# A change to a kernel

A Trainium2 kernel in raw Bass. Each change is traced through the code before it is run; then its result is given, and at the end why.

## The inputs

From the reference program:

~~~python
D_MODEL = 1024
BATCH = 1
SEQ = 1024
DEPTH = 1
SSM_WIDTH = 512
SSM_GROUP = 16
SSM_GROUPS = SSM_WIDTH // SSM_GROUP
SSM_STATE = 64
STEP_MIN = 0.001
STEP_MAX = 0.1
RET_HEADS = 4
RET_DK = 128
RET_DV = 256
RET_QK_WIDTH = RET_HEADS * RET_DK
RET_V_WIDTH = RET_HEADS * RET_DV
RET_CHUNK = 128
ROPE_BASE = 10000.0
D_FF = 4 * D_MODEL
EPS = 1e-6
IN_WIDTH = SSM_WIDTH + 2 * RET_QK_WIDTH + 2 * RET_V_WIDTH + 2 * D_MODEL
IN_SPLITS = (
    SSM_WIDTH,
    SSM_WIDTH + RET_QK_WIDTH,
    SSM_WIDTH + 2 * RET_QK_WIDTH,
    SSM_WIDTH + 2 * RET_QK_WIDTH + RET_V_WIDTH,
    SSM_WIDTH + 2 * RET_QK_WIDTH + 2 * RET_V_WIDTH,
    SSM_WIDTH + 2 * RET_QK_WIDTH + 2 * RET_V_WIDTH + D_MODEL,
)
kernel_name = "hybrid_s5_retention_gated_trunk"
_drawn_inputs = setup_inputs
def setup_inputs(seed: int = 0) -> dict:
    key = jax.random.key(seed)
    ks = jax.random.split(key, 24)
    f32 = jnp.float32
    nrm = lambda k, shape, scale: jax.random.normal(k, shape, f32) * scale
    G, P, C = SSM_GROUPS, SSM_STATE, SSM_GROUP
    x = jax.random.normal(ks[0], (BATCH, SEQ, D_MODEL), f32)
    w_in = nrm(ks[1], (DEPTH, D_MODEL, IN_WIDTH), D_MODEL ** -0.5)
    lam_re = -0.5 + nrm(ks[2], (DEPTH, G, P), 0.01)
    lam_im = math.pi * jnp.broadcast_to(jnp.arange(P, dtype=f32), (DEPTH, G, P)) + nrm(ks[3], (DEPTH, G, P), 0.01)
    b_re = nrm(ks[4], (DEPTH, G, P, C), (2.0 * C) ** -0.5)
    b_im = nrm(ks[5], (DEPTH, G, P, C), (2.0 * C) ** -0.5)
    c_re = nrm(ks[6], (DEPTH, G, C, P), (2.0 * P) ** -0.5)
    c_im = nrm(ks[7], (DEPTH, G, C, P), (2.0 * P) ** -0.5)
    d_skip = nrm(ks[8], (DEPTH, SSM_WIDTH), 1.0)
    log_step = jax.random.uniform(ks[9], (DEPTH, G), f32, math.log(STEP_MIN), math.log(STEP_MAX))
    w_glu = nrm(ks[10], (DEPTH, SSM_WIDTH, SSM_WIDTH), SSM_WIDTH ** -0.5)
    b_glu = nrm(ks[11], (DEPTH, SSM_WIDTH), 0.01)
    w_proj_ssm = nrm(ks[12], (DEPTH, SSM_WIDTH, D_MODEL), SSM_WIDTH ** -0.5)
    w_proj_ret = nrm(ks[13], (DEPTH, RET_V_WIDTH, D_MODEL), RET_V_WIDTH ** -0.5)
    w_out = nrm(ks[14], (DEPTH, D_MODEL, D_MODEL), D_MODEL ** -0.5)
    norm_mix = 1.0 + nrm(ks[15], (DEPTH, D_MODEL), 0.02)
    norm_mlp = 1.0 + nrm(ks[16], (DEPTH, D_MODEL), 0.02)
    w_up = nrm(ks[17], (DEPTH, D_MODEL, D_FF), D_MODEL ** -0.5)
    w_down = nrm(ks[18], (DEPTH, D_FF, D_MODEL), D_FF ** -0.5)
    norm_final = 1.0 + nrm(ks[19], (D_MODEL,), 0.02)
    return {"x": x, "w_in": w_in, "lam_re": lam_re, "lam_im": lam_im,
            "b_re": b_re, "b_im": b_im, "c_re": c_re, "c_im": c_im,
            "d_skip": d_skip, "log_step": log_step, "w_glu": w_glu, "b_glu": b_glu,
            "w_proj_ssm": w_proj_ssm, "w_proj_ret": w_proj_ret, "w_out": w_out,
            "norm_mix": norm_mix, "norm_mlp": norm_mlp, "w_up": w_up, "w_down": w_down,
            "norm_final": norm_final}
def setup_inputs(seed=0):
    import zlib
    import numpy as np
    out = dict(_drawn_inputs(seed))
    spreads = {}
    factors = {'lam_re': 64.0,
     'lam_im': 37.744,
     'b_re': 52.496,
     'b_im': 53.168,
     'c_re': 53.048,
     'c_im': 53.04,
     'log_step': 38.336,
     'b_glu': 45.957,
     'norm_mix': 3.938,
     'norm_mlp': 3.286,
     'norm_final': 8.182}
    for name, (base, spread) in spreads.items():
        noise = np.random.default_rng([zlib.crc32(name.encode()), seed]).standard_normal(out[name].shape)
        drawn = base * np.exp(spread * noise) if base else spread * noise
        out[name] = __import__('jax').numpy.asarray(drawn.astype(out[name].dtype))
    for name, factor in factors.items():
        out[name] = (out[name] * factor).astype(out[name].dtype)
    return out
~~~

## The kernel

This version passes the check below. Parts that the changes do not touch are left out, as marked.

~~~python
from contextlib import ExitStack
import concourse.bass as bass
from concourse import mybir
F32 = mybir.dt.float32
F32R = mybir.dt.float32r
BF16 = mybir.dt.bfloat16
I32 = mybir.dt.int32
ALU = mybir.AluOpType
ACT = mybir.ActivationFunctionType
P = 128
SEQ = 1024
D = 1024
KT = D // P
NCH = SEQ // P
HALF = 512
# ... lines 16 to 18 left out
N_PLAIN = 2
N_WIN = N_FB - N_PLAIN
FT = FB // P
KH = KT // 2
SSM = 512
GROUPS, STATE, CH = 32, 64, 16
T = P // CH
NT = SEQ // T
MT = SSM // P
PAIRS = GROUPS // 2
QP = PAIRS // MT
GB = 2 * QP
HEADS, DK, DV = 4, 128, 256
EPS = 1e-6
# ... lines 33 to 38 left out
LD_U, LD_GATE, LD_GLU, LD_PA, LD_RET, LD_PB, LD_OUT, LD_MLP = 0, 4, 20, 22, 26, 50, 58, 66
GR_U, GR_GATE, GR_GLU, GR_PA, GR_RET, GR_PB, GR_OUT, GR_MLP = 0, 1, 5, 6, 8, 16, 18, 20
OUT_U, OUT_GATE, OUT_GLU, OUT_PA, OUT_RET, OUT_PB, OUT_OUT, OUT_MLP = 0, 8, 40, 48, 64, 128, 144, 160
PLAIN_OUT = 20
OUT_WIN = OUT_MLP + PLAIN_OUT * N_PLAIN
SP_Z, SP_Y, SP_YA, SP_YB, SP_M, SP_Z2, SP_HID = 0, 16, 20, 28, 36, 52, 68
# ... lines 45 to 47 left out
STEPS_FIRST, STEPS_MID, STEPS_LAST = (2, 3, 7), (1, 2, 5), (0, 1, 4)
LN2 = (0.693359375, -2.12194440e-4)
MAGIC = 12582912.0
ROOT_BITS = 1597463007.0 - 2.0 ** 22 - 2.0 ** 30
# ... lines 52 to 66 left out
class Chain:
    def __init__(self, eng, sem):
        self.eng, self.sem, self.n, self.off, self.mark = eng, sem, 0, 0, 0
    def link(self, ins):
        self.n += 1
        ins.then_inc(self.sem, 1)
# ... lines 73 to 79 left out
def build(nc, t):
    with ExitStack() as ctx:
        def sb(name, shape, dt=F32, where=ctx):
            return where.enter_context(nc.sbuf_tensor(name, shape, dt))
# ... lines 84 to 89 stand in the diff
        with ExitStack() as r:
            w_hi = sb("w_hi", [P, 2, KT, HALF], F32R, r)
            w_lo = sb("w_lo", [P, 2, KT, HALF], F32R, r)
        with ExitStack() as r:
# ... lines 94 to 102 left out
            with ExitStack() as q:
                s3_hi = sb("s3_hi", [P, KH, HALF], F32R, q)
                s3_lo = sb("s3_lo", [P, KH, HALF], F32R, q)
                s2_hi = sb("s2_hi", [P, KH, HALF], F32R, q)
                s2_lo = sb("s2_lo", [P, KH, HALF], F32R, q)
                s4_hi = sb("s4_hi", [P, KH, HALF], F32R, q)
                s4_lo = sb("s4_lo", [P, KH, HALF], F32R, q)
            s_part = sb("s_part", [P, KH, HALF], F32, r)
            s3_sum = sb("s3_sum", [P, KH, HALF], F32, r)
# ... lines 112 to 114 left out
            s2_sum = sb("s2_sum", [P, KH, HALF], F32, r)
            s1_sum = sb("s1_sum", [P, KH, HALF], F32, r)
            s4_sum = sb("s4_sum", [P, KH, HALF], F32, r)
        ctx.enter_context(nc.sbuf_tensor("region0", [P, 4 * KT * HALF], F32))
        with ExitStack() as r:
            z_hi = sb("z_hi", [P, KT, SEQ], F32R, r)
            z_lo = sb("z_lo", [P, KT, SEQ], F32R, r)
# ... lines 122 to 129 left out
        ctx.enter_context(nc.sbuf_tensor("region1", [P, 2 * KT * SEQ], F32))
# ... lines 131 to 140 left out
        spin = sb("spin", [P, 2, PAIRS], F32, ph)
        skip_glu = sb("skip_glu", [P, 2, MT], F32, ph)
        dskip, bglu = skip_glu[:, 0, :], skip_glu[:, 1, :]
        with ExitStack() as r:
            x_in = sb("x_in", [P, NCH, D], F32, r)
        with ExitStack() as r:
            u_all = sb("u_all", [P, MT, T, NT], F32, r)
# ... lines 148 to 154 stand in the diff
            ss1 = sb("ss1", [P, NCH], F32, r)
            rs1 = sb("rs1", [P, NCH], F32, r)
            x_junk = sb("x_junk", [P, D], BF16, r)
            prm = sb("prm", [P, P], F32, r)
# ... lines 159 to 208 left out
        with ExitStack() as r:
# ... lines 210 to 219 left out
            with ExitStack() as q:
                sb("tmp_first", [P, 2, HALF], F32, q)
                h_junk = sb("h_junk", [P, D], BF16, q)
        acc = ctx.enter_context(nc.psum_tensor("acc", [P, 4, HALF], F32))
        aux = ctx.enter_context(nc.psum_tensor("aux", [P, 4, HALF], F32))
        u_dram = nc.dram_tensor("u_dram", (MT, P, T, NT), F32, kind="Internal").ap()
        y_dram = nc.dram_tensor("y_dram", (MT, P, T, NT), F32, kind="Internal").ap()
        gate_dram = nc.dram_tensor("gate_dram", (2 * KT, P, SEQ), F32, kind="Internal").ap()
# ... lines 228 to 234 stand in the diff
        ls_wide = sem("ls_wide")
        prm_turned = sem("prm_turned")
# ... lines 237 to 246 left out
        hi_done = sem("hi_done")
# ... lines 248 to 250 left out
        lo_done = sem("lo_done")
        chain_v = sem("chain_v")
        tick_pool = sem("tick_pool")
        tick_act = sem("tick_act")
# ... lines 255 to 261 stand in the diff
        ct_turned = sem("ct_turned")
        ct_ready = sem("ct_ready")
# ... lines 264 to 271 left out
        scanned = sem("scanned")
# ... lines 273 to 306 left out
        s_done = sem("s_done")
# ... lines 308 to 326 left out
        def _(sp):
            def load(n, src, k=2, waits=None):
                s = n % 2 if waits is None else waits[1]
                if waits is not None:
                    sp.wait_ge(w_ready, waits[0])
                elif n >= 2:
# ... lines 333 to 342 stand in the diff
            load(0, w_in[:, 0:2, 0:HALF])
            sp.dma_start(ls_raw[STATE:STATE + PAIRS, 0:2], t["log_step"].rearrange("a (q e) -> (a q) e", e=2),
                         allow_slow_non_contiguous=True).then_inc(ls_in, 16)
            for i, name in enumerate(("lam_re", "lam_im")):
                sp.dma_start(prm[i * PAIRS:(i + 1) * PAIRS, :], t[name][0].rearrange("(q e) p -> q (e p)", e=2))\
                  .then_inc(lam_in, 16)
            for i, name in enumerate(("d_skip", "b_glu")):
                r0 = 2 * PAIRS + i * MT
                sp.dma_start(prm[r0:r0 + MT, :], t[name].rearrange("a (m p) -> (a m) p", p=P)).then_inc(lam_in, 16)
            sp.dma_start(x_in[:, 4, :], x_rows[:, 4, :]).then_inc(x_ready[4], 16)
# ... lines 353 to 358 stand in the diff
                    sp.dma_start(c_raw[:, ri, :, gp * STATE:(gp + 1) * STATE],
                                 t[name][0].rearrange("(m g) c p -> (g c) m p", m=MT)).then_inc(par_in, 16)
# ... lines 361 to 368 stand in the diff
                    load(n, w_in[:, 4 * (i % 2):4 * (i % 2) + 4,
                                 bass.ds(b * HALF + (COL_GATE + i // 2 * (HALF // 2)), HALF // 2)],
                         k=4, waits=(b * 4 + (n - 1), n % 2))
            w_glu = t["w_glu"][0].rearrange("(k p) c -> p k c", p=P)
            for i in range(2):
                load(LD_GLU + i, w_glu[:, 2 * i:2 * i + 2, :])
# ... lines 375 to 378 left out
            with sp.Fori(0, HEADS) as h:
# ... lines 380 to 383 left out
                for i in range(4):
                    n = LD_RET + 2 + i
                    sp.wait_ge(w_ready, h * 6 + (n - 1))
# ... lines 387 to 408 left out
            def load_block(g, first):
                for i in range(2):
                    if first:
                        sp.wait_ge(second_ready, 3 + i)
                    else:
                        sp.wait_ge(dn_ready, g * 2 + (i - 1))
                    sp.dma_start(stage[:, i, :].rearrange("p (k c) -> p k c", k=KH),
                                 w_up[:, KH * i:KH * i + KH, bass.ds(g * FB + N_PLAIN * FB, FB)]).then_inc(raw[i], 16)
                for j in range(2):
                    sp.wait_ge(t_ready, g * 7 + (4 if j == 0 else 7))
# ... lines 419 to 424 left out
            sp.wait_ge(dn_ready, 2 * N_WIN)
            nfin = t["norm_final"]
            sp.dma_start(nf, bass.AP(tensor=nfin.tensor, offset=0, ap=[[0, P], [1, D]])).then_inc(nf_in, 16)
            for p, c in enumerate(DOWN_ORDER[:-1]):
                sp.wait_ge(f_scaled, p + 1)
                sp.dma_start(out_rows[:, c, :], h_res[:, c, :]).then_inc(stored, 16)
            sp.wait_ge(f_done, 1)
            sp.dma_start(out_rows[:, DOWN_ORDER[-1], 0:HALF], h_res[:, DOWN_ORDER[-1], 0:HALF]).then_inc(stored, 16)
# ... lines 433 to 475 stand in the diff
                for i in range(2):
                    n = LD_PA + 2 * j + i
                    regular(n, GR_PA + j, i, n // 2, OUT_GLU + 8 * j)
            with pool.Fori(0, HEADS) as h:
# ... lines 480 to 490 stand in the diff
                cast(raw[n % 2], 16 * (g_slot + i // 2 + 1), n % 2, GR_PB % 2, 2 * i, freed=OUT_PB - 8 if i == 0 else None)
            pool.wait_ge(lo_done, SP_YB + KT)
            for base, gr in ((LD_PB, GR_PB), (LD_OUT, GR_OUT)):
                for j in range(1 if base == LD_PB else 0, 2):
                    for i in range(4):
                        n = base + 4 * j + i
                        regular(n, gr + j, i, g_slot + (n - LD_PB) // 2, OUT_PB + 8 * (gr + j - GR_PB) - 8)
            def plain_split(n, dst_hi, dst_lo, done):
                s = n % 2
                pool.wait_ge(raw[s], 16 * (g_slot + (n - LD_PB) // 2 + 1))
                nc.gpsimd.tensor_copy(dst_hi, stage[:, s, :]).then_inc(hi_pool, 1)
                pool.wait_ge(hi_pool, done)
# ... lines 503 to 506 left out
            pool.wait_ge(out_ready, OUT_MLP - 8)
# ... lines 508 to 514 left out
            def win_block(g, first):
# ... lines 516 to 518 left out
                seen = g_slot + (LD_MLP - LD_PB) // 2 + 2 * N_PLAIN
                def piece(i, src):
                    slot = i % 3
# ... lines 522 to 559 left out
        def _(pe):
# ... lines 561 to 566 left out
            def features(n, slot, units, col, a_hi, a_lo, half, w_wait=None):
                if n >= 4:
                    wait_bank(n)
                for k in range(units):
                    if w_wait is not None and k % 2 == 0:
                        pe.wait_ge(w_ready, w_wait + k // 2)
                    mm = three(acc[:, n % 4, :], w_hi[:, slot, k, col:col + P], w_lo[:, slot, k, col:col + P],
                               a_hi[:, k, half * HALF:(half + 1) * HALF], a_lo[:, k, half * HALF:(half + 1) * HALF],
# ... lines 575 to 586 stand in the diff
                        mm = three(acc[:, (n0 + m) % 4, :], w_hi[:, slot, k, m * P:(m + 1) * P],
                                   w_lo[:, slot, k, m * P:(m + 1) * P], a_hi[:, k, half * HALF:(half + 1) * HALF],
# ... lines 589 to 599 stand in the diff
                for b in range(2):
# ... lines 601 to 609 stand in the diff
                        if c < 4:
                            mm = nc.tensor.matmul(out, x, diag[:, c, :], start=True, stop=True)
# ... lines 612 to 617 stand in the diff
                    for m in range(MT):
# ... lines 619 to 634 stand in the diff
                features(OUT_U + MT + m, GR_U % 2, KT, m * P, z_hi, z_lo, 1)
                if m == 0:
                    turn_c()
            def batch(b, steps):
                def gate(o):
                    d, half = o // 2, o % 2
                    n = OUT_GATE + o
                    slot = (GR_GATE + o // 4) % 2
# ... lines 643 to 714 left out
            for j in range(2):
                for half in range(2):
                    for d in range(4):
# ... lines 718 to 720 left out
                        features(n, (GR_PA + j) % 2, MT, d * P, y_hi, y_lo, half,
                                 w_wait=LD_PA + 2 * j + 1 if half == 0 and d == 0 else None)
# ... lines 723 to 828 left out
            for j in range(2):
                for d in range(4):
                    for half in range(2):
# ... lines 832 to 834 left out
                        slot = (GR_PB + j) % 2
# ... lines 836 to 843 left out
            def turn_z2(c):
                pe.wait_ge(z2_scaled, c + 1)
                for b in range(2):
                    n = 2 * c + b
                    if n >= 4:
                        pe.wait_ge(lo_done, SP_Z2 + n - 3)
                    for q in range(4):
                        k = 4 * b + q
                        mm = nc.tensor.transpose(aux[:, n % 4, q * P:(q + 1) * P], zb[:, c % 2, k * P:(k + 1) * P],
                                                 ident[:])
                    mm.then_inc(z2_turned, 1)
            for j in range(2):
                for c in range(NCH):
                    n = OUT_OUT + 8 * j + c
                    slot = (GR_OUT + j) % 2
# ... lines 859 to 869 left out
            def down_tile(n0, i, p, c, j, h0, waits):
                pe.wait_ge(out_free, n0 + (i - 3))
                if j == 0 and p % 4 == 0:
                    pe.wait_ge(lo_done, h0 + 2 + p // 2)
# ... lines 874 to 880 left out
            def down(n0, h0, waits, order):
                for j in range(2):
                    for p, c in enumerate(order):
                        down_tile(n0, 8 * j + p, p, c, j, h0, waits)
            def down_rows(n0, h0, waits, order):
                for p, c in enumerate(order):
                    for j in range(2):
                        down_tile(n0, 2 * p + j, p, c, j, h0, waits)
            def plain_block(f):
                n0 = OUT_MLP + PLAIN_OUT * f
                if f == 0:
                    pe.wait_ge(lo_done, SP_Z2 + 8)
# ... lines 893 to 900 stand in the diff
                        for k in range(KT):
# ... lines 902 to 906 left out
                            mm = three(acc[:, n % 4, :], pw_hi[:, k, q * P:(q + 1) * P],
# ... lines 908 to 910 left out
                down(n0 + 4, SP_HID + 4 * f, [(w_ready, LD_MLP + 3 + j) if f == 0 else (second_ready, 3 + j) for j in range(2)], range(NCH))
            def win_block(g, first, last=False):
                a = {"A11": (m_hi[:, 0:KH, 0:HALF], m_lo[:, 0:KH, 0:HALF]),
                     "A12": (m_hi[:, KH:KT, 0:HALF], m_lo[:, KH:KT, 0:HALF]),
# ... lines 915 to 926 stand in the diff
                        pe.wait_ge(taken, g * 7 + (i - 4))
                    for k in range(KH):
                        mm = three(aux[:, i % 4, :], t_hi[:, i % 3, k, :], t_lo[:, i % 3, k, :],
# ... lines 930 to 939 left out
        @block.scalar
# ... lines 941 to 946 stand in the diff
                    act.wait_ge(ss_done, c)
                nc.scalar.activation(x_junk[:], x_in[:, c, :], ACT.Square, accum_out=ss1[:, c:c + 1])\
                  .then_inc(ss_done, 1)
            def hi_z(c):
# ... lines 951 to 981 stand in the diff
            nc.scalar.activation(coef[:, 2, :], aux[:, 3, 40:40 + PAIRS], ACT.Copy).then_inc(prm_ready, 1)
            square_x(6)
            square_x(7)
            for c in range(4, NCH):
                hi_z(c)
            def take_ct():
                act.wait_ge(ct_turned, 1)
                for ri, dst in enumerate((ctr, cti)):
                    for gp in range(2):
                        rows = slice(gp * STATE, (gp + 1) * STATE)
                        src = aux[rows, ri, :].rearrange("p (m q e c) -> p m q e c", q=QP, e=2, c=CH)[:, :, :, gp, :]
                        ins = nc.scalar.activation(dst[rows, :, :].rearrange("p (m q) c -> p m q c", m=MT), src, ACT.Copy)
                        ins.then_inc(ct_ready, 1) if ri == 1 and gp == 1 else None
            for n in range(8):
                half, m = n // MT, n % MT
                act.wait_ge(out_ready, OUT_U + n + 1)
# ... lines 998 to 1012 left out
            def batch(b, steps):
                def gate(o):
# ... lines 1015 to 1018 left out
                    nc.scalar.activation(gate_t[:, o % 2, :], acc[:, o % 4, :], ACT.Sigmoid).then_inc(out_free, 1)
# ... lines 1020 to 1022 left out
                def store_y():
                    act.wait_ge(y_prod, b + 1)
                    nc.scalar.activation(y_blk[:].rearrange("p (q e) s -> p e q s", e=2),
                                         aux[:, 2:4, :].rearrange("p e (q s) -> p e q s", q=QP), ACT.Copy)\
                      .then_inc(y_copied, 1)
                    act.wait_ge(y_copied, b + 1)
                    for j in range(T):
# ... lines 1030 to 1035 stand in the diff
                        act.wait_ge(kern, b + 1)
                        nc.scalar.activation(abt[:].rearrange("p r q s -> p r (q s)"), aux[:, 0:2, :], ACT.Copy)\
                          .then_inc(ab_ready, 1)
                        nc.scalar.activation(toep[0:CH, :, :].rearrange("p (b g) s -> p b (g s)", b=2),
                                             aux[0:CH, 2:4, :], ACT.Copy).then_inc(kern_ready, 1)
# ... lines 1041 to 1046 left out
                    if o == steps[2]:
# ... lines 1048 to 1053 left out
                        act.dma_start(y_ch[:],
                                      y_dram[bass.ds(b, 1)].rearrange("a p j n -> (a p) (j n)")).then_inc(y_back, 16)
                        if steps is not STEPS_LAST:
                            load_u(b + 1)
            def gelu_sigmoid(b):
                act.wait_ge(gelu_arg, b + 1)
                nc.scalar.activation(tb[:], ta[:], ACT.Sigmoid, scale=1.5957691216057308).then_inc(gelu_sig, 1)
            load_u(0)
            batch(0, STEPS_FIRST)
# ... lines 1063 to 1069 stand in the diff
            hi_split(y_hi[:, MT - 1, :], y_raw[:, MT - 1, :])
            for half in range(2):
# ... lines 1072 to 1315 left out
        def _(dve):
# ... lines 1317 to 1321 left out
            def weight_lo(n, slot, u0, done):
                dve.wait_ge(hi_pool, done)
# ... lines 1324 to 1326 left out
            def rstd(dst, a, width, done=None):
# ... lines 1328 to 1332 left out
                for step in range(3):
                    to = dst if step == 2 else y
                    if w == 1:
                        link(V.tensor_scalar(y2, y, y, m, ALU.mult, ALU.mult))
                        ins = V.tensor_scalar(to, y2, 1.5, y, ALU.add, ALU.mult)
                    else:
                        link(V.tensor_tensor(y2, y, y, ALU.mult))
                        link(V.tensor_tensor(y2, y2, m, ALU.mult))
                        ins = V.scalar_tensor_tensor(out=to, in0=y2, scalar=1.5, in1=y, op0=ALU.add, op1=ALU.mult)
                    if step == 2 and done is not None:
                        ins.then_inc(done, 1)
# ... lines 1344 to 1356 stand in the diff
            def root_x(c):
                dve.wait_ge(ss_done, c + 1)
                rstd(rs1[:, c:c + 1], ss1[:, c:c + 1], D, x_rooted)
            def root_rows(p, n, told):
                dve.wait_ge(ss_done, p + n)
# ... lines 1362 to 1364 left out
                for i in rows:
                    ins = V.tensor_scalar(m[i], a[i], -0.5 / D, -0.5 * EPS, ALU.mult, ALU.add)
                link(ins)
                for i in rows:
                    ins = V.tensor_scalar(bits[i], m[i].bitcast(I32), 1, None, ALU.arith_shift_right)
                link(ins)
                for i in rows:
                    ins = V.tensor_scalar(y[i].bitcast(I32), bits[i], -1.0, ROOT_BITS, ALU.mult, ALU.add)
                link(ins)
                for step in range(3):
                    for i in rows:
                        ins = V.tensor_scalar(y2[i], y[i], y[i], m[i], ALU.mult, ALU.mult)
                    link(ins)
                    for i in rows:
                        ins = V.tensor_scalar(r[i] if step == 2 else y[i], y2[i], 1.5, y[i], ALU.add, ALU.mult)
                        if step == 2 and told:
                            ins.then_inc(x_rooted, 1)
                    if step < 2 or not told:
                        link(ins)
            root_x(0)
            dve.wait_ge(x_rooted, 1)
            root_x(1)
            dve.wait_ge(x_rooted, 2)
# ... lines 1388 to 1398 stand in the diff
                    slot_of[name] = len(slot_of)
                return coef[:, slot_of[name], :]
            def ts(dst, src, s1, s2, o1, o2=None):
                if o2 is None:
# ... lines 1403 to 1432 left out
            stt(ex, ex, 1.0, ibits[:, 0, :].bitcast(F32), ALU.add, ALU.mult)
# ... lines 1434 to 1441 stand in the diff
            ts(sk, ang, 1.0 / big, MAGIC, ALU.mult, ALU.add)
# ... lines 1443 to 1451 left out
            stt(th, sk, -b4[3], th, ALU.mult, ALU.add)
            V.tensor_scalar(ek1, ek1, MAGIC, None, ALU.subtract)
# ... lines 1454 to 1461 stand in the diff
            V.tensor_tensor(ek1, ek, ek1, ALU.subtract)
            stt(th, sk, -h4[0], th, ALU.mult, ALU.add)
# ... lines 1464 to 1870 left out
            def lo_s1(u):
                s_lo(5 + u, m_lo[:, 2 * u:2 * u + 2, HALF:SEQ], raw_pair(s1_sum, u), m_hi[:, 2 * u:2 * u + 2, HALF:SEQ])
            def lo_s(n, hi, lo, src, u):
                s_lo(n, lo[:, 2 * u:2 * u + 2, :], raw_pair(src, u), hi[:, 2 * u:2 * u + 2, :])
# ... lines 1875 to 1883 left out
            def plain_block(f):
                n0 = OUT_MLP + PLAIN_OUT * f
                dve.wait_ge(out_free, n0)
                for n in range(4):
                    q, half = n % FT, n // FT
                    hs = slice(half * HALF, (half + 1) * HALF)
                    dve.wait_ge(out_free, n0 + n + 1)
# ... lines 1891 to 1903 left out
                for j, p in down(n0 + 4, range(NCH)):
# ... lines 1905 to 1909 left out
                    if f == 0 and (j, p) == (1, 3):
# ... lines 1911 to 1924 stand in the diff
                                hi.rearrange("p k c -> p (k c)").bitcast(F32), ALU.subtract).then_inc(second_ready, 1)
            def dw_lo_part(g, j):
                dve.wait_ge(dw_cast, g * 2 + (1 + j))
                V.tensor_tensor(dw_lo[:, j, :, :].rearrange("p k c -> p (k c)"), stage[:, j, :],
                                dw_hi[:, j, :, :].rearrange("p k c -> p (k c)").bitcast(F32), ALU.subtract)\
                 .then_inc(dn_ready, 1)
            def win_block(g, last):
                h0, n0 = g * 4 + 4 * N_PLAIN, g * 7
                x, u, w, v = [tmp[:, i, :] for i in range(3)] + [c_tmp[:]]
                def add(dst, src, bank):
                    V.tensor_tensor(dst, src, aux[:, bank, :], ALU.add).then_inc(taken, 1)
                def square(c, n):
                    dve.wait_ge(taken, n0 + n)
# ... lines 1938 to 1944 left out
                dve.wait_ge(prod, n0 + 2)
# ... lines 1946 to 1991 left out
            def pair_rstd(p):
# ... lines 1993 to 2002 left out
                for step in range(3):
# ... lines 2004 to 2006 left out
                    ins = V.tensor_scalar(d1 if step == 2 else y1, t1, 1.5, y1, ALU.add, ALU.mult)
# ... lines 2008 to 2041 left out
~~~

## The check

Each version is built for the chip and then run in the instruction-level simulator with its race detector on. The run must end, and the outputs must be finite and agree with the reference within bounds. A version can fail by a data race, a semaphore race, a deadlock, NaN or inf, wrong values, a read of memory that it has not written, or a refusal by the build. The simulator fills memory that was never written with NaN and refuses most reads of bytes that still belong to an earlier tile.

## Change 1, to the kernel above

~~~diff
--- before.py
+++ after.py
@@ -84,6 +84,7 @@
         def sem(name):
             return ctx.enter_context(nc.semaphore(name))
         ident = sb("ident", [P, P])
+        nm = sb("nm", [P, KT])
         rs_bits = sb("rs_bits", [P, 4], I32)
         rs_tmp = sb("rs_tmp", [P, 4, 4])
         stage = sb("stage", [P, 2, 2 * HALF])
@@ -148,7 +149,8 @@
         y_raw = sb("y_raw", [P, MT, SEQ], F32, ph)
         with ExitStack() as r:
             sb("x_upper", [P, NCH // 2, D], F32, r)
-            nmix = sb("nmix", [P, D], F32, r)
+            nm_raw = sb("nm_raw", [KT, P], F32, r)
+            sb("n_pad", [P, D - P], F32, r)
             sb("z_pad", [P, D], F32, r)
             c_raw = sb("c_raw", [P, 2, MT, P], F32, r)
             b_raw = sb("b_raw", [P, 2, PAIRS, CH], F32, r)
@@ -228,7 +230,10 @@
         ma_dram = nc.dram_tensor("ma_dram", (KT, P, SEQ), F32, kind="Internal").ap()
         out_rows = t["out"][0].rearrange("(c p) d -> p c d", p=P)
         x_rows = t["x"][0].rearrange("(c p) d -> p c d", p=P)
-        const_in = sem("const_in")
+        nm_in = sem("nm_in")
+        nm_turned = sem("nm_turned")
+        nm_ready = sem("nm_ready")
+        weighed = sem("weighed")
         ident_in = sem("ident_in")
         lam_in = sem("lam_in")
         ls_in = sem("ls_in")
@@ -255,7 +260,6 @@
         ss_done = sem("ss_done")
         x_scaled = sem("x_scaled")
         x_rooted = sem("x_rooted")
-        x_weighted = sem("x_weighted")
         diag_ready = sem("diag_ready")
         z_turned = sem("z_turned")
         u_out = sem("u_out")
@@ -333,10 +337,7 @@
                     sp.wait_ge(w_ready, n - 1)
                 sp.dma_start(stage[:, s, :].rearrange("p (k c) -> p k c", k=k), src).then_inc(raw[s], 16)
             w_in = t["w_in"][0].rearrange("(k p) c -> p k c", p=P)
-            nmix_row = t["norm_mix"]
             sp.dma_start(x_in[:, 0, :], x_rows[:, 0, :]).then_inc(x_ready[0], 16)
-            sp.dma_start(ident[:], t["ident"]).then_inc(ident_in, 16)
-            sp.dma_start(nmix[:], bass.AP(tensor=nmix_row.tensor, offset=0, ap=[[0, P], [1, D]])).then_inc(const_in, 16)
             sp.dma_start(x_in[:, 1, :], x_rows[:, 1, :]).then_inc(x_ready[1], 16)
             for c in range(2, 4):
                 sp.dma_start(x_in[:, c, :], x_rows[:, c, :]).then_inc(x_ready[c], 16)
@@ -353,6 +354,7 @@
             load(1, w_in[:, 2:4, 0:HALF])
             for c in range(5, NCH):
                 sp.dma_start(x_in[:, c, :], x_rows[:, c, :]).then_inc(x_ready[c], 16)
+            load(2, w_in[:, 4:6, 0:HALF])
             halves = [slice(gp * STATE, (gp + 1) * STATE) for gp in range(2)]
             for gp, rows in enumerate(halves):
                 for ri, name in enumerate(("c_re", "c_im")):
@@ -361,8 +363,7 @@
                 for ri, name in enumerate(("b_re", "b_im")):
                     sp.dma_start(b_raw[rows, ri, :, :], t[name][0, gp::2, :, :].rearrange("g p c -> p g c"))\
                       .then_inc(par_in, 16)
-            for i in range(2, 4):
-                load(i, w_in[:, 2 * i:2 * i + 2, 0:HALF])
+            load(3, w_in[:, 6:8, 0:HALF])
             with sp.Fori(0, MT) as b:
                 for i in range(4):
                     n = LD_GATE + i
@@ -433,43 +434,50 @@
             sp.wait_ge(stored, 16 * (NCH + 1))
         @block.gpsimd
         def _(pool):
-            def split(ready, count, s, slot, u0, n_done, freed=None, quiet=None):
+            def weigh(s, k0, k, done):
+                w = stage[:, s, :].rearrange("p (k c) -> p k c", k=k)
+                for i in range(k):
+                    ins = nc.gpsimd.tensor_scalar(w[:, i, :], w[:, i, :], nm[:, k0 + i:k0 + i + 1], None, ALU.mult)
+                ins.then_inc(weighed, 1)
+                pool.wait_ge(weighed, done)
+            def split(ready, count, s, slot, u0, n_done, freed=None, norm=None):
                 if freed is not None:
                     pool.wait_ge(out_ready, freed)
                 pool.wait_ge(ready, count)
                 if not isinstance(n_done, int):
                     pool.sem_inc(tick_pool, 1)
+                if norm is not None:
+                    weigh(s, *norm)
                 dst_hi = w_hi[:, slot, u0:u0 + 2, :].rearrange("p k c -> p (k c)")
                 dst_lo = w_lo[:, slot, u0:u0 + 2, :].rearrange("p k c -> p (k c)")
                 nc.gpsimd.tensor_copy(dst_hi, stage[:, s, :]).then_inc(hi_pool, 1)
                 pool.wait_ge(hi_pool, n_done)
-                if quiet is not None:
-                    pool.wait_ge(x_scaled, quiet)
                 nc.gpsimd.tensor_tensor(dst_lo, stage[:, s, :], dst_hi.bitcast(F32), ALU.subtract)\
                   .then_inc(w_ready, 1)
-            def cast(ready, count, s, slot, u0, freed=None):
+            def cast(ready, count, s, slot, u0, freed=None, norm=None):
                 if freed is not None:
                     pool.wait_ge(out_ready, freed)
                 pool.wait_ge(ready, count)
                 pool.sem_inc(tick_pool, 1)
+                if norm is not None:
+                    weigh(s, *norm)
+                    pool.sem_inc(tick_pool, 1)
                 dst_hi = w_hi[:, slot, u0:u0 + 2, :].rearrange("p k c -> p (k c)")
                 nc.gpsimd.tensor_copy(dst_hi, stage[:, s, :]).then_inc(hi_pool, 1)
-            def regular(n, gr, i, seen, freed, quiet=None):
+            def regular(n, gr, i, seen, freed, norm=None):
                 split(raw[n % 2], 16 * (seen + 1), n % 2, gr % 2, 2 * i, n + 1, freed=freed if i == 0 else None,
-                      quiet=quiet)
-            pool.wait_ge(const_in, 16)
-            for c in range(4):
-                pool.wait_ge(ss_done, c + 1)
-                nc.gpsimd.tensor_tensor(x_in[:, c, :], x_in[:, c, :], nmix[:], ALU.mult).then_inc(x_weighted, 1)
+                      norm=norm)
+            pool.wait_ge(nm_ready, 1)
             for i in range(4):
-                regular(LD_U + i, GR_U, i, i // 2, None)
+                regular(LD_U + i, GR_U, i, i // 2, None, norm=(2 * i, 2, i + 1))
             with pool.Fori(0, MT) as b:
                 for i in range(4):
                     n = LD_GATE + i
                     freed = b * 8 + (OUT_GATE - 4 if i < 2 else OUT_GATE)
                     cast(raw[n % 2], b * 32 + 16 * (n // 2 + 1), n % 2, (GR_GATE + i // 2) % 2, 2 * (i % 2),
-                         freed=freed if i % 2 == 0 else None)
+                         freed=freed if i % 2 == 0 else None, norm=(4 * (i % 2), 4, b * 4 + (n + 1)))
             pool.wait_ge(w_ready, LD_GLU)
+            pool.wait_ge(scanned, MT)
             for i in range(2):
                 regular(LD_GLU + i, GR_GLU, i, (LD_GLU + i) // 2, OUT_GLU - 4)
             for j in range(2):
@@ -480,11 +488,13 @@
                 for i in range(2):
                     n = LD_RET + i
                     cast(raw[n % 2], h * 16 + 16 * (LD_RET // 2 + 1), n % 2, GR_RET % 2, 2 * i,
-                         freed=h * 16 + (OUT_RET - 8) if i == 0 else None)
+                         freed=h * 16 + (OUT_RET - 8) if i == 0 else None,
+                         norm=(4 * i, 4, h * 6 + (n + 1 - (LD_RET - LD_GLU))))
                 for i in range(4):
                     n = LD_RET + 2 + i
                     cast(raw_qkv[n % 2], h * 96 + 48 * (i // 2 + 1), n % 2, (GR_RET + 1) % 2, 2 * i,
-                         freed=h * 16 + OUT_RET if i == 0 else None)
+                         freed=h * 16 + OUT_RET if i == 0 else None,
+                         norm=(2 * i, 2, h * 6 + (n + 1 - (LD_RET - LD_GLU))))
             g_slot = LD_RET // 2 + HEADS
             for i in range(4):
                 n = LD_PB + i
@@ -575,12 +585,14 @@
                                k == 0, k == units - 1)
                 mm.then_inc(out_ready, 1)
                 return mm
-            def quad(n0, slot, units, a_hi, a_lo, half, w_wait, a_wait=None, hooks={}):
+            def quad(n0, slot, units, a_hi, a_lo, half, w_wait, a_wait=None, hooks={}, last_lo=None):
                 for k in range(units):
                     if k % 2 == 0:
                         pe.wait_ge(w_ready, w_wait + k // 2)
                     if a_wait is not None:
                         pe.wait_ge(lo_done, a_wait + k)
+                    if last_lo is not None and k == 4:
+                        pe.wait_ge(lo_done, last_lo)
                     for m in range(4):
                         if k == 0 and n0 >= 4:
                             wait_bank(n0 + m)
@@ -589,11 +601,12 @@
                                    a_lo[:, k, half * HALF:(half + 1) * HALF], k == 0, k == units - 1)
                         if k == units - 1:
                             mm.then_inc(out_ready, 1)
+                    if last_lo is not None and k == 1:
+                        turn_prm()
                     for c in hooks.get(k, ()):
                         turn_x(c)
             def turn_x(c):
                 if c < 4:
-                    pe.wait_ge(x_weighted, c + 1)
                     pe.wait_ge(diag_ready, c + 1)
                 else:
                     pe.wait_ge(x_scaled, c - 3)
@@ -601,9 +614,11 @@
                     n = 2 * c + b
                     if n >= 8:
                         pe.wait_ge(lo_done, SP_Z + n - 3)
+                    if n == 4:
+                        pe.wait_ge(nm_ready, 1)
                     if n == 11:
                         pe.wait_ge(prm_ready, 1)
-                    bank = acc if c in (2, 3) else aux
+                    bank = acc if c < 2 else aux
                     for q in range(4):
                         k = 4 * b + q
                         out, x = bank[:, n % 4, q * P:(q + 1) * P], x_in[:, c, k * P:(k + 1) * P]
@@ -612,6 +627,13 @@
                         else:
                             mm = nc.tensor.transpose(out, x, ident[:])
                     mm.then_inc(z_turned, 1)
+            def turn_prm():
+                pe.wait_ge(lam_in, 16 * 4)
+                pe.wait_ge(ls_wide, 1)
+                pe.wait_ge(lo_done, SP_Z + 8)
+                nc.tensor.transpose(aux[:, 3, 0:40], prm[0:40, :], ident[0:40, 0:40])
+                nc.tensor.transpose(aux[:, 3, 40:40 + PAIRS], prm[STATE:STATE + PAIRS, :],
+                                    ident[STATE:STATE + PAIRS, STATE:STATE + PAIRS]).then_inc(prm_turned, 1)
             def turn_c():
                 pe.wait_ge(par_in, 16 * 8)
                 for ri in range(2):
@@ -619,16 +641,13 @@
                         mm = nc.tensor.transpose(aux[:, ri, m * P:(m + 1) * P], c_raw[:, ri, m, :], ident[:])
                 mm.then_inc(ct_turned, 1)
             pe.wait_ge(ident_in, 16)
+            pe.wait_ge(nm_in, 16)
+            nc.tensor.transpose(aux[:, 0, 0:KT], nm_raw[:], ident[0:KT, 0:KT]).then_inc(nm_turned, 1)
             for c in range(4):
                 turn_x(c)
-            pe.wait_ge(lam_in, 16 * 4)
-            pe.wait_ge(ls_wide, 1)
-            pe.wait_ge(lo_done, SP_Z + 4)
-            nc.tensor.transpose(aux[:, 3, 0:40], prm[0:40, :], ident[0:40, 0:40])
-            nc.tensor.transpose(aux[:, 3, 40:40 + PAIRS], prm[STATE:STATE + PAIRS, :],
-                                ident[STATE:STATE + PAIRS, STATE:STATE + PAIRS]).then_inc(prm_turned, 1)
-            pe.wait_ge(lo_done, SP_Z + 8)
-            quad(OUT_U, GR_U % 2, KT, z_hi, z_lo, 0, LD_U + 1, hooks={1: (4,), 2: (5,), 4: (6,), 5: (7,)})
+            pe.wait_ge(lo_done, SP_Z + 7)
+            quad(OUT_U, GR_U % 2, KT, z_hi, z_lo, 0, LD_U + 1, hooks={2: (4,), 3: (5,), 4: (6,), 5: (7,)},
+                 last_lo=SP_Z + 8)
             for m in range(MT):
                 if m == 0:
                     pe.wait_ge(lo_done, SP_Z + 16)
@@ -893,8 +912,9 @@
                 for half in range(2):
                     for q in range(FT):
                         n = n0 + FT * half + q
-                        if f == 0 and n in (OUT_MLP + 1, OUT_MLP + 2):
-                            turn_z2(NCH - 3 + n - OUT_MLP)
+                        if f == 0 and n == OUT_MLP + 1:
+                            turn_z2(NCH - 2)
+                            turn_z2(NCH - 1)
                         if f == 0 and half == 1 and q == 0:
                             pe.wait_ge(lo_done, SP_Z2 + 16)
                         pe.wait_ge(out_free, n - 3)
@@ -915,12 +935,12 @@
                      "A22": (m_hi[:, KH:KT, HALF:SEQ], m_lo[:, KH:KT, HALF:SEQ]),
                      "S1": (m_hi[:, 0:KH, HALF:SEQ], m_lo[:, 0:KH, HALF:SEQ]),
                      "S2": (s2_hi, s2_lo), "S3": (s3_hi, s3_lo), "S4": (s4_hi, s4_lo)}
-                if first:
-                    pe.wait_ge(s_done, 8)
-                else:
+                if not first:
                     pe.wait_ge(taken, g * 7)
                 for i, name in enumerate(("A11", "S2", "S3", "S1", "A22", "S4", "A12")):
                     pe.wait_ge(t_ready, g * 7 + (i + 1))
+                    if first and i in (1, 2, 3, 5):
+                        pe.wait_ge(s_done, 2 * (1, 2, 3, 0, 4)[i - 1])
                     if i == 4:
                         pe.wait_ge(p1_in, g + 1)
                     if i > 4:
@@ -941,6 +961,8 @@
         def _(act):
             def hi_split(dst, src):
                 nc.scalar.activation(dst, src, ACT.Copy).then_inc(hi_done, 1)
+            act.dma_start(ident[:], t["ident"]).then_inc(ident_in, 16)
+            act.dma_start(nm_raw[:], t["norm_mix"].rearrange("a (k p) -> (a k) p", p=P)).then_inc(nm_in, 16)
             def square_x(c):
                 act.wait_ge(x_ready[c], 16)
                 if c >= 1:
@@ -951,31 +973,32 @@
                 for b in range(2):
                     n = 2 * c + b
                     act.wait_ge(z_turned, n + 1)
-                    bank = acc if c in (2, 3) else aux
+                    bank = acc if c < 2 else aux
                     hi_split(z_hi[:, 4 * b:4 * b + 4, c * P:(c + 1) * P],
                              bank[:, n % 4, :].rearrange("p (k s) -> p k s", k=4))
             def diag_x(c):
                 act.wait_ge(x_rooted, c + 1)
                 nc.scalar.activation(diag[:, c, :], ident[:], ACT.Copy, scale=rs1[:, c:c + 1]).then_inc(diag_ready, 1)
             square_x(0)
-            act.wait_ge(ident_in, 16)
             square_x(1)
+            act.wait_ge(nm_turned, 1)
+            nc.scalar.activation(nm[:], aux[:, 0, 0:KT], ACT.Copy).then_inc(nm_ready, 1)
+            square_x(2)
             diag_x(0)
-            square_x(2)
             square_x(3)
             diag_x(1)
             hi_z(0)
-            square_x(4)
             hi_z(1)
+            diag_x(2)
+            diag_x(3)
             act.wait_ge(ls_in, 16)
             nc.scalar.activation(prm[STATE:STATE + PAIRS, :].rearrange("p (e s) -> p e s", e=2),
                                  ls_raw[STATE:STATE + PAIRS, 0:2].unsqueeze(2).broadcast_to([PAIRS, 2, STATE]),
                                  ACT.Copy).then_inc(ls_wide, 1)
-            diag_x(2)
-            diag_x(3)
-            square_x(5)
             hi_z(2)
             hi_z(3)
+            square_x(4)
+            square_x(5)
             act.wait_ge(prm_turned, 1)
             nc.scalar.activation(coef[:, 0:2, :], aux[:, 3, 0:2 * PAIRS].rearrange("p (i q) -> p i q", i=2), ACT.Copy)
             nc.scalar.activation(skip_glu[:], aux[:, 3, 2 * PAIRS:40].rearrange("p (i m) -> p i m", i=2), ACT.Copy)
@@ -1030,6 +1053,8 @@
                         act.dma_start(y_dram[bass.ds(b, 1), :, j, :].rearrange("a (g c) n -> (a c) g n", c=CH),
                                       y_blk[j * CH:(j + 1) * CH, :, :]).then_inc(y_sent, 16)
                 for o in range(8):
+                    if o == 7 and steps is STEPS_LAST:
+                        gelu_sigmoid(b)
                     gate(o)
                     if o == steps[0]:
                         act.wait_ge(ab_turned, b + 1)
@@ -1063,7 +1088,6 @@
             with act.Fori(1, MT - 1) as b:
                 batch(b, STEPS_MID)
             batch(MT - 1, STEPS_LAST)
-            gelu_sigmoid(MT - 1)
             for i in range(2):
                 act.wait_ge(gate_sent[i], 64 * MT)
             act.wait_ge(y_done, MT)
@@ -1344,13 +1368,12 @@
                     else:
                         link(ins)
             def norm_x(c):
-                V.scalar_tensor_tensor(out=x_in[:, c, :], in0=x_in[:, c, :], scalar=rs1[:, c:c + 1], in1=nmix[:],
-                                       op0=ALU.mult, op1=ALU.mult).then_inc(x_scaled, 1)
+                V.tensor_scalar(x_in[:, c, :], x_in[:, c, :], rs1[:, c:c + 1], None, ALU.mult).then_inc(x_scaled, 1)
             def lo_z(c):
                 for b in range(2):
                     n = 2 * c + b
                     dve.wait_ge(hi_done, SP_Z + n + 1)
-                    bank = acc if c in (2, 3) else aux
+                    bank = acc if c < 2 else aux
                     lo_split(z_lo[:, 4 * b:4 * b + 4, c * P:(c + 1) * P],
                              bank[:, n % 4, :].rearrange("p (k s) -> p k s", k=4),
                              z_hi[:, 4 * b:4 * b + 4, c * P:(c + 1) * P])
@@ -1388,11 +1411,12 @@
             root_rows(2, 2, True)
             for c in range(4):
                 lo_z(c)
-            dve.wait_ge(const_in, 16)
             for p in (4, 6):
                 root_rows(p, 2, False)
                 norm_x(p)
                 norm_x(p + 1)
+            lo_z(4)
+            lo_z(5)
             slot_of = {"lr": 0, "li": 1, "ls": 2}
             def cf(name):
                 if name not in slot_of:
@@ -1434,8 +1458,8 @@
             tt(step, ex, ibits[:, 1, :].bitcast(F32), ALU.mult)
             V.tensor_tensor(arg, lr, step, ALU.mult)
             tt(ang, li, step, ALU.mult)
-            lo_z(4)
-            lo_z(5)
+            lo_z(6)
+            lo_z(7)
             big = 2.0 * math.pi * 1024.0
             b4, h4 = parts(big, 4), parts(math.pi / 2, 4)
             V.tensor_scalar(ex, arg, -175.0, 175.0, ALU.max, ALU.min)
@@ -1454,8 +1478,6 @@
             ts(sk, th, 2.0 / math.pi, MAGIC, ALU.mult, ALU.add)
             exp_bits(0, ek1)
             ts(sk, sk, MAGIC, None, ALU.subtract)
-            lo_z(6)
-            lo_z(7)
             def gate_lo(b, i):
                 n = LD_GATE + i
                 weight_lo(n, (GR_GATE + i // 2) % 2, 2 * (i % 2), b * 4 + (n + 1))
@@ -1911,14 +1933,15 @@
                         form_s3(0)
                     if f == 0 and (j, p) == (1, 6):
                         second_lo(2, dw_lo[:, 0, :, :], dw_hi[:, 0, :, :])
-                    if f == 1 and j == 0 and p in (1, 3):
-                        lo_s(1 + p // 2, s2_hi, s2_lo, s2_sum, p // 2)
-                    if f == 1 and j == 0 and p in (5, 7):
-                        lo_s(1 + p // 2, s3_hi, s3_lo, s3_sum, p // 2 - 2)
-                    if f == 1 and j == 1 and p in (0, 2):
-                        lo_s1(p // 2)
-                    if f == 1 and j == 1 and p in (4, 6):
-                        lo_s(5 + p // 2, s4_hi, s4_lo, s4_sum, p // 2 - 2)
+                    if f == 1 and (j, p) in ((0, 1), (0, 4)):
+                        lo_s(1 + p // 4, s2_hi, s2_lo, s2_sum, p // 4)
+                    if f == 1 and (j, p) in ((0, 7), (1, 1)):
+                        lo_s(3 + j, s3_hi, s3_lo, s3_sum, j)
+                    if f == 1 and j == 1 and p in (3, 5):
+                        lo_s1(p // 2 - 1)
+                if f == 1:
+                    for u in range(2):
+                        lo_s(7 + u, s4_hi, s4_lo, s4_sum, u)
             def second_lo(i, dst, hi):
                 dve.wait_ge(second_cast, i + 1)
                 V.tensor_tensor(dst.rearrange("p k c -> p (k c)"), stage[:, i % 2, :],
~~~

### Trace

1. Hunks in order.
- Allocation: new `nm` [P,8]. `nmix` [P,D] becomes `nm_raw` [8,128] plus `n_pad` [P,896].
- Semaphores: `const_in` and `x_weighted` go; `nm_in`, `nm_turned`, `nm_ready`, `weighed` arrive.
- SP: the ident and nmix loads leave, and `load(2)` moves ahead of the c/b parameter loads.
- Pool: `weigh` multiplies `stage` by `nm` in `split` and `cast`. The x weighting is removed, and `wait_ge(scanned, MT)` precedes GLU.
- PE: `quad` gains `last_lo`. `turn_x` swaps acc and aux. `turn_prm` moves inside `quad`, and `nm_raw` is transposed into aux bank 0.
- PE MLP: both last `turn_z2` calls come before tile OUT_MLP+1, and `s_done` waits are per operand.
- ACT: two DMAs, a new order of squares, diags and `hi_z`, and an earlier last `gelu_sigmoid`.
- DVE: `norm_x` drops the weight, `lo_z(4..7)` move, and `lo_s` calls are respread.

2. Layout. `nm_raw` takes 128*4 = 512 bytes per partition and `n_pad` 896*4 = 3584. Together that is 4096, the size of `nmix`, so this exchange by itself does not move `z_pad` and `c_raw`. `nm` adds 32 bytes; the total cannot be formed from the printed lines.

3. Is the algebra preserved? z becomes x*rs, and the norm moves to the rows of w_in. Row k*128+p needs `nm[p,k]`. `nm_raw` is "a (k p) -> (a k) p", and its transpose puts element (p,k) in `aux[:, 0, 0:KT]`. LD_U load i holds k = 2i, 2i+1 and gets norm `(2*i, 2, i+1)`. A gate load holds `4*(i%2)` onward in four pieces and gets the same k0. The first retention load source lines are left out; norms `(4*i,4)` and `(2*i,2)` fit 256-wide gate columns and 512-wide q, k, v columns. The other pool users (GLU, PA, PB, OUT) pass no norm.

4. Counts of `weighed`. LD_U gives 1..4. The gate wait is `b*4 + (n + 1)`: b=0 gives 5..8, b=1 gives 9..12, b=3 gives 17..20. Retention subtracts LD_RET-LD_GLU = 6, so n=26 at h=0 gives 21, n=31 gives 26, h=1 starts at 27, and h=3 ends at 44. Each matches one increment per call.

5. Can a stage slot be touched while it is weighed? The DMA for n+2 waits on `w_ready`, which follows the low part of load n. DVE `weight_lo` waits on `hi_pool`, incremented by the copy issued after `pool.wait_ge(weighed, done)`. Only the last of the k multiplies increments, but each Q7 core works through its own 16 partitions in issue order, as the Trainium skill's GPSIMD page says. The multiplies cover disjoint columns, and the following copy reads the same partitions per core. The scalar operand is an SBUF [P,1] fp32. Pool reads `nm` after `nm_ready`. Closed.

6. First `nm` chain. ACT issues both DMAs; PE waits `ident_in` and `nm_in`, then transposes a [8,128] input against `ident[0:8,0:8]`. ACT copies after `nm_turned`. The removed ACT wait on `ident_in` is carried by `nm_turned`, because PE waited on ident before it, and `diag_x(0)` comes later. Bank 0 of aux is next written by turn_x(2), n=4, which has `pe.wait_ge(nm_ready, 1)`.

7. Raw x on PE. With `x_weighted` gone, is x loaded? `diag_ready` follows `x_rooted`, which follows `ss_done`, which follows the square that waited on `x_ready[c]`. Pool no longer writes x_in, so nothing else writes chunks 0 to 3.

8. Banks. c=0,1 give n=0..3 in acc 0..3; c=2,3 give n=4..7 in aux 0..3. ACT, DVE and PE all use the test `c < 2`. `quad` writes acc without `wait_bank`, after `lo_done >= SP_Z+7`, so n=0..3 have been read. The k<4 operands need n=0,2,4,6, which count 7 covers; k>=4 also needs n=7, closed by `last_lo=SP_Z + 8` (already waited for in `turn_prm`). `turn_prm` writes aux 3 after lo 8. n=8 waits lo 5, the previous reader of aux 0; n=11 waits lo 8 and `prm_ready`; n=15 waits lo 12.

9. A cycle at start? ACT: squares 0 and 1, nm, square 2, diag 0, square 3, diag 1, `hi_z(0)`, `hi_z(1)`, diag 2 and 3, `ls_wide`, `hi_z(2)`, `hi_z(3)`, squares 4 and 5, then `prm_turned`. DVE's root_rows(2,2) needs ss_done 4, already issued. PE's turn_prm sits after k=1 and needs w_ready 1, `ls_wide` and lo 8, none of which needs `prm_turned`. DVE root_rows(4) needs ss_done 6. root_rows(6) needs 8, after `prm_turned`, which DVE does not hold up. turn_x(4) after k=2 needs x_scaled 1 and w_ready 2.

10. `load(2)` now waits for w_ready 1 before the par loads. w_ready 1 needs load 0 and `nm_ready`, neither behind this point of SP. `load(3)` waits for 2, which load 2 feeds. turn_c's par_in comes after `quad`, so k=6 only needs load 3. DVE lo_z(5) needs hi of n=11, then `prm_ready`, which ACT gives before `hi_z(4)`. lo_z(6) and lo_z(7) follow coefficient work that needs only that. No cycle.

11. DVE neighbours. `V.tensor_tensor(arg, ...)` is still followed by `tt(ang, ...)` and two lo_z calls before its use. After `ts(sk, sk, MAGIC...)` the removed lo_z calls leave the `ek1` subtraction next. Its `ek1` input was written before two `ts` calls; the bodies of `ts` and `link` are partly left out. `norm_x` reads rs1 after a linked last step.

12. `scanned >= MT`: its increments are left out. Pool waits after all gate casts, and the scan of the last batch shows no need of GLU weights. `gelu_sigmoid` before gate 7 needs gelu_arg 4, whose data leave ACT at o == 4. Whether DVE asks for gate 7 first is unseen; gate_t goes to DRAM from ACT.

13. `turn_z2(7)` before tile OUT_MLP+1 needs z2_scaled 8 and lo SP_Z2+12, the parts of chunk 5. If DVE produced those only after tile OUT_MLP+1, PE would hang. The deciding DVE lines are left out; turn_z2(6) already needed lo 10 there, and chunk 7's scale uses the zb slot freed by chunk 5.

14. `s_done`. PE i=1,2,3,5 wait for 2, 4, 6, 8. DVE order: (0,1)→1, (0,4)→2, (0,7)→3, (1,1)→4, (1,3) and (1,5) with u = 0, 1→5, 6, then 7, 8 after the loop. S2, S3, S1, S4 match. A11 and A22 do not use these lows; `lo_s1` writes k 0..3 of the second half, while A22 reads k 4..7. PE may now write aux before DVE finishes the down tiles. The z2 parts in aux were read by lo SP_Z2+16, which PE waited for in f=0. The down bank lines are left out. Moving the s4 lows later leaves PE waiting on DVE only.

15. Weighing. No fault follows from the printed lines. The riskiest new access is Pool's in-place multiply of `stage`, closed by `pool.wait_ge(weighed, done)` and the later `hi_pool` and `w_ready`. The swapped PSUM banks are closed by lo 7, `nm_ready` and `prm_ready`. The residue is the unseen DVE order around `turn_z2(7)` and the last gelu, where a hang would show first. The forecast is a pass.

Verdict before the run: it passes the check (chance of passing: 76 in 100).

### Result

The version passed the check. It also gave the right result on a Trainium2 chip.

## Why change 1 passed

A near version failed with a data race:

~~~text
PsumBankConflict: PSUM bank conflict (core 0): PE WRITE(acc) and the earlier Activation READ(acc) both use PSUM bank 3, partitions 0-31, and nothing orders them: the earlier instruction is Activation instruction #20 and engine PE is only synchronized with Activation instructions through #19.
Prior Instruction I-5546 : ACT Activation wait:S[z_turned]>=8 out=[dt.float32r@z_hi_set+4480:[[8192, 128], [1024, 4], [1, 128]]] in=[dt.float32@acc_set+1536:[[2048, 128], [1, 512]], 0, 1, 0] func=ActivationFunctionType.Copy  update:S[hi_done]++1
[cut]
~~~

From that version to this one (the hunks that bear on the fault; one other is left out):

~~~diff
--- before.py
+++ after.py
@@ -602,4 +602,6 @@
                         if k == units - 1:
                             mm.then_inc(out_ready, 1)
+                    if last_lo is not None and k == 1:
+                        turn_prm()
                     for c in hooks.get(k, ()):
                         turn_x(c)
@@ -617,5 +619,5 @@
                     if n == 11:
                         pe.wait_ge(prm_ready, 1)
-                    bank = acc if c in (2, 3) else aux
+                    bank = acc if c < 2 else aux
                     for q in range(4):
                         k = 4 * b + q
@@ -626,4 +628,11 @@
                             mm = nc.tensor.transpose(out, x, ident[:])
                     mm.then_inc(z_turned, 1)
+            def turn_prm():
+                pe.wait_ge(lam_in, 16 * 4)
+                pe.wait_ge(ls_wide, 1)
+                pe.wait_ge(lo_done, SP_Z + 8)
+                nc.tensor.transpose(aux[:, 3, 0:40], prm[0:40, :], ident[0:40, 0:40])
+                nc.tensor.transpose(aux[:, 3, 40:40 + PAIRS], prm[STATE:STATE + PAIRS, :],
+                                    ident[STATE:STATE + PAIRS, STATE:STATE + PAIRS]).then_inc(prm_turned, 1)
             def turn_c():
                 pe.wait_ge(par_in, 16 * 8)
@@ -634,13 +643,7 @@
             pe.wait_ge(ident_in, 16)
             pe.wait_ge(nm_in, 16)
-            nc.tensor.transpose(acc[:, 0, 0:KT], nm_raw[:], ident[0:KT, 0:KT]).then_inc(nm_turned, 1)
+            nc.tensor.transpose(aux[:, 0, 0:KT], nm_raw[:], ident[0:KT, 0:KT]).then_inc(nm_turned, 1)
             for c in range(4):
                 turn_x(c)
-            pe.wait_ge(lam_in, 16 * 4)
-            pe.wait_ge(ls_wide, 1)
-            pe.wait_ge(lo_done, SP_Z + 4)
-            nc.tensor.transpose(aux[:, 3, 0:40], prm[0:40, :], ident[0:40, 0:40])
-            nc.tensor.transpose(aux[:, 3, 40:40 + PAIRS], prm[STATE:STATE + PAIRS, :],
-                                ident[STATE:STATE + PAIRS, STATE:STATE + PAIRS]).then_inc(prm_turned, 1)
             pe.wait_ge(lo_done, SP_Z + 7)
             quad(OUT_U, GR_U % 2, KT, z_hi, z_lo, 0, LD_U + 1, hooks={2: (4,), 3: (5,), 4: (6,), 5: (7,)},
@@ -971,5 +974,5 @@
                     n = 2 * c + b
                     act.wait_ge(z_turned, n + 1)
-                    bank = acc if c in (2, 3) else aux
+                    bank = acc if c < 2 else aux
                     hi_split(z_hi[:, 4 * b:4 * b + 4, c * P:(c + 1) * P],
                              bank[:, n % 4, :].rearrange("p (k s) -> p k s", k=4))
@@ -1371,5 +1374,5 @@
                     n = 2 * c + b
                     dve.wait_ge(hi_done, SP_Z + n + 1)
-                    bank = acc if c in (2, 3) else aux
+                    bank = acc if c < 2 else aux
                     lo_split(z_lo[:, 4 * b:4 * b + 4, c * P:(c + 1) * P],
                              bank[:, n % 4, :].rearrange("p (k s) -> p k s", k=4),
~~~

The easiest place to break is the start of `quad`: its first matmuls write `acc` banks 0 to 3 with `start` at k == 0, and the only wait for the readers of those banks just ahead of them is `pe.wait_ge(lo_done, SP_Z + 7)`; the `w_ready` wait inside `quad` concerns the weights. That count proves that transposes n=0 to 6 have been read by ACT and DVE; n=7 may still be under way.

In the near version `bank = acc if c in (2, 3) else aux` put n=4 to 7 into `acc`, so n=7 lay in `acc` bank 3. The message names that read: `wait:S[z_turned]>=8` is n=7, `acc_set+1536` is bank 3 (3 × 512), and `z_hi_set+4480` is 4 × 1024 + 3 × 128, chunk 3. PE was synchronized only through #19, which fits n=6.

With `bank = acc if c < 2 else aux` on PE, ACT and DVE alike, `acc` holds n=0 to 3, and count 7 covers all four. n=7 now lies in `aux` bank 3, so the parameter transposes moved into `turn_prm`, which has `pe.wait_ge(lo_done, SP_Z + 8)`; the earlier `SP_Z + 4` would no longer cover that bank.

The deciding rule is the PSUM page's: two engines must not access one bank and quadrant at once. The message applies it as a conflict with no ordering.

The trace in hindsight. One clause of step 10 is false: `load(3)` waits for `w_ready` 2, which the split of load 1 supplies, while load 2 supplies the third count; load 1 stands ahead on SP, so the finding of no cycle holds. Step 8 decided it: it placed n=0 to 3 in `acc` and n=4 to 7 in `aux`, tied count 7 to the first four, and checked lo 8 for `turn_prm`, lo 5 for n=8 and lo 12 for n=15; all recount. Steps 4 and 14 recount too: `weighed` ends at 44, and `s_done` waits run 2, 4, 6, 8. Steps 3, 11, 12, 13 and 14 leaned in part on left-out lines. The pass settles in the simulator the doubts about the last `gelu_sigmoid`, `turn_z2(NCH - 1)`, the unprinted down banks and the `ts` neighbours; the chip run gave the right result as well.

To carry over. When a wait before a PSUM write is one count short of all earlier readers, work out which bank the uncounted reader uses, and when tiles swap banks, recheck the wait of every other writer of the banks they move into.
